# A change to a kernel

A Trainium2 kernel in raw Bass. Each change is traced through the code before it is run; then its result is given, and at the end why.

## The inputs

From the reference program:

~~~python
D_MODEL = 1024
BATCH = 1
SEQ = 256
DEPTH = 2
N_MIXERS = 3
D_FF = 2816
N_SUB = 3
EPS = 1e-6
A_HEADS = 8
A_DK = D_MODEL // A_HEADS
A_DV = D_MODEL // A_HEADS
A_CHUNK = 64
B_HEADS = 8
B_DH = D_MODEL // (2 * B_HEADS)
B_ROT = B_DH // 4
ROPE_THETA = 500000.0
Q_BLOCK = 128
C_WIDTH = 3
N_A = (DEPTH + 2) // N_MIXERS
N_B = (DEPTH + 1) // N_MIXERS
N_C = DEPTH // N_MIXERS
HEAD_DIM = 64
NSA_HEADS = 8
NSA_KV_GROUPS = 2
NSA_HPG = NSA_HEADS // NSA_KV_GROUPS
NSA_WIDTH = NSA_HEADS * HEAD_DIM
KV_WIDTH = NSA_KV_GROUPS * HEAD_DIM
CMP_BLOCK = 32
CMP_STRIDE = 16
CMP_HIDDEN = 128
SEL_BLOCK = 64
SEL_TOPK = 16
WINDOW = 512
GM_GROUPS = 8
GM_CHUNK = 128
GM_WIDTH = GM_GROUPS * HEAD_DIM
N_BRANCH = 2
ROPE_THETA_2 = 10000.0
NEG = -1e30
FORCE = 1e4
IN_SIZES = [NSA_WIDTH, 6 * KV_WIDTH, 3 * NSA_HEADS, 2 * GM_WIDTH, D_MODEL, D_MODEL]
IN_WIDTH = sum(IN_SIZES)
IN_SPLITS = np.cumsum(IN_SIZES)[:-1].tolist()
_drawn_inputs = setup_inputs
def setup_inputs(seed=0):
    out = dict(first_inputs(seed))
    for name, value in second_inputs(seed + 1).items():
        if name != "x":
            out[name + "_2"] = value
    return out
def setup_inputs(seed=0):
    import zlib
    import numpy as np
    out = dict(_drawn_inputs(seed))
    spreads = {}
    factors = {'a_onorm': 4.339,
     'b_qk_g': 5.111,
     'b_subln': 54.256,
     'cmp_pe_2': 52.242,
     'gm_ln_g_2': 61.268,
     'gm_ln_b_2': 69.567,
     'gm_bs_2': 46.308,
     'cmp_w1_2': 3.975,
     'cmp_w2_2': 3.597,
     'ffn_w_in_2': 3.253,
     'ffn_w_out_2': 3.278}
    for name, (base, spread) in spreads.items():
        noise = np.random.default_rng([zlib.crc32(name.encode()), seed]).standard_normal(out[name].shape)
        drawn = base * np.exp(spread * noise) if base else spread * noise
        out[name] = __import__('jax').numpy.asarray(drawn.astype(out[name].dtype))
    for name, factor in factors.items():
        out[name] = (out[name] * factor).astype(out[name].dtype)
    return out
~~~

## The kernel

This version passes the check below. Parts that the changes do not touch are left out, as marked.

~~~python
import math
from contextlib import ExitStack
import concourse.bass as bass
from concourse import mybir
F32 = mybir.dt.float32
F32R = mybir.dt.float32r
I32 = mybir.dt.int32
ACT = mybir.ActivationFunctionType
ALU = mybir.AluOpType
AX = mybir.AxisListType.X
P = 128
S = 256
# ... lines 13 to 15 left out
F = 2816
CF = 256
NF = F // CF
PIECE = 2048
RING = 3
# ... lines 21 to 63 left out
    def next(self, sem, by=1):
        name = label(sem)
        self.n[name] = self.n.get(name, 0) + by
        per = self.per.get(name, 0) if self.i is not None else 0
        return self.i * per + self.n[name] if per else self.n[name]
    def enter(self, i, per):
        self.i, self.per, self.before = i, {label(s): k for s, k in per}, dict(self.n)
# ... lines 71 to 80 left out
def build(nc, T, out, upto=99):
    with ExitStack() as ctx:
        def sb(name, shape, dt=F32):
            return ctx.enter_context(nc.sbuf_tensor(name, shape, dt))
        def sem(name):
            return ctx.enter_context(nc.semaphore(name))
# ... lines 87 to 90 left out
        raw = sb("raw", [P, RING, PIECE])
        wH = sb("wH", [P, RING, PIECE], F32R)
        wL = sb("wL", [P, RING, PIECE], F32R)
# ... lines 94 to 107 left out
        firstH, firstL = ([nc.alloc_sbuf_tensor_at(f"first{part}{q}", [P, PIECE], F32R,
# ... lines 109 to 127 left out
        ang = sb("ang", [P, 2, NT, 8])
        wrap = sb("wrap", [P, 2, NT, 8])
        lam = sb("lam", [P, 8])
        ones = sb("ones", [P, 1])
        st = sb("st", [P, 8])
        rstd = sb("rstd", [P, NT])
        scl = sb("scl", [P, ND])
        gcol = sb("gcol", [P, 2 * ND])
        gT = sb("gT", [2 * ND, P])
        acc = sb("acc", [P, 4])
        ssq = sb("ssq", [P, 2 * NT])
        modf = M[:, 0:2 * D].rearrange("p (t d s) -> p t d s", t=NT, d=ND)
        start_ = [M[:, ARENA - (n + 1) * PIECE:ARENA - n * PIECE] for n in range(START_RING)]
        PT = PY[:, :, :].rearrange("p (t b) (d s) -> p t (b d) s", t=NT, s=P)
        xH2 = xH[:, :, :].rearrange("p (b d) s -> p b (d s)", d=2)
        xL2 = xL[:, :, :].rearrange("p (b d) s -> p b (d s)", d=2)
        ident = cst[:, C_ID:C_ID + P]
        shf = sh[:, :, :, :].rearrange("p a t f -> p (a t f)")
        keys_ = [M[:, n * D:(n + 1) * D] for n in (0, 3)]
        query_ = [M[:, n * D:(n + 1) * D] for n in (1, 4)]
        total_ = query_
        swept_ = [M[:, n * D:(n + 1) * D] for n in (2, 5)]
        keep_ = M[:, 6 * D:7 * D]
        att = M[:, 7 * D:8 * D].rearrange("p (h s) -> p h s", s=P)
        attX = M[:, 8 * D:8 * D + 512].rearrange("p (h s) -> p h s", s=P)
        v_ = M[:, 8 * D + 512:10 * D + 512].rearrange("p (t n) -> p t n", t=NT)
        g_ = M[:, 10 * D + 512:12 * D + 512].rearrange("p (t n) -> p t n", t=NT)
        qk_, sq_ = M[:, 0:D], M[:, D:2 * D]
        qT = M[:, 2 * D:4 * D].rearrange("p (h s) -> p h s", s=S)
        kT = M[:, 4 * D:6 * D].rearrange("p (h s) -> p h s", s=S)
        vB = M[:, 6 * D:8 * D].rearrange("p (t n) -> p t n", t=NT)
        p_ = [M[:, n * D:(n + 1) * D].rearrange("p (m s) -> p m s", s=S) for n in (8, 9)]
        a_ = [M[:, (20 + n) * 512:(21 + n) * 512].rearrange("p (h s) -> p h s", s=S) for n in range(2)]
        aT = [M[:, (22 + n) * 512:(23 + n) * 512] for n in range(2)]
        rot = M[:, 24 * 512:25 * 512].rearrange("p (n t g d) -> p n t g d", n=4, t=NT, g=8)
        on_ = [M[:, n * D:(n + 1) * D] for n in range(NT)]
        v2_ = M[:, 0:512].rearrange("p (b t n) -> p b t n", b=2, t=NT)
        qT2 = M[:, 512:1536].rearrange("p (h s) -> p h s", s=S)
        kT2 = M[:, 1536:2560].rearrange("p (b g s) -> p b g s", b=2, g=2)
        kcT = M[:, 2560:2592].rearrange("p (g n) -> p g n", g=2)
        gates = M[:, 2720:2768].rearrange("p (t h c b) -> p t h c b", t=NT, h=4, c=2)
        pc_ = pcs[:, :].rearrange("p (t h c n) -> p t h c n", t=NT, h=4, c=2)[:, :, :, :, 0:NCMP]
        pcf = pcs[:, :].rearrange("p (m n) -> p m n", n=32)[:, :, 0:NCMP]
        hcv_ = hcv[:, :, :].rearrange("p g (c n) -> p g c n", c=2)[:, :, :, 0:NCMP]
        kd_ = M[:, 3072:4096].rearrange("p (b t g c n) -> p b t g c n", b=2, t=NT, g=2, c=2)
        cT_ = M[:, 4096:4096 + 544].rearrange("p (j n w) -> p j n w", j=2, n=8)
        w1_ = [M[:, 5120:7168], M[:, 8192:10240]]
        rt_ = M[:, 7168:8192]
        a2_ = [M[:, n:n + D].rearrange("p (m s) -> p m s", s=S) for n in (3072, 4096)]
        aT2 = [M[:, n:n + D] for n in (5120, 6144)]
        u_ = M[:, 7168:8192].rearrange("p (t n) -> p t n", t=NT)
        vg_ = M[:, 9216:10240].rearrange("p (t n) -> p t n", t=NT)
        ws_ = M[:, 10240:11264].rearrange("p (g s) -> p g s", s=P)
        yT = M[:, 11264:12288]
        ln_ = M[:, 12288:13312].rearrange("p (a n) -> p a n", a=2)
        cd_ = xn[:, 0, :].rearrange("p (t m c n) -> p t m c n", t=NT, m=4, c=2)
        qr_ = xn[:, 1, :].rearrange("p (t n) -> p t n", t=NT)
        y_ = shf.rearrange("p (t n) -> p t n", t=NT)
        sg_ = [ada[:, n, :].rearrange("p (t n) -> p t n", t=NT) for n in range(2)]
        vb2 = M[:, 12800:13312]
        pec = sb("pec", [P, 2])
        hrow = rt_[:, 512:512 + 2 * P]
        kct = rt_[:, 0:256].rearrange("p (n g d) -> p n g d", n=4, g=2)
        kcd = rt_[:, 256:512].rearrange("p (g c n) -> p g c n", g=2, c=2)
        bn_ = sb("bn_", [P, NT, 6])
        mv_ = sb("mv_", [P, NT, 2])
        C_ = lambda at, n: cst[:, at:at + n]
        cos2 = C_(C_COS, NT * 32).rearrange("p (t n) -> p t n", t=NT)
        sin2 = C_(C_SIN, NT * 32).rearrange("p (t n) -> p t n", t=NT)
        stu = sb("stu", [P, 2, 16])
        causal = cst[:, C_CAUSAL:C_CAUSAL + P]
        st8 = sb("st8", [P, 4, 32])
        GUf = GU[:, :, :].rearrange("p b n -> p (b n)")
        PAf = PY[:, 0:2, :].rearrange("p b n -> p (b n)")
        PBf = PY[:, 2:4, :].rearrange("p b n -> p (b n)")
        PAb, PBb = PY[:, 0:2, :], PY[:, 2:4, :]
        TMf = TM[:, :, :].rearrange("p b n -> p (b n)")
        s_const = sem("s_const")
        s_in = sem("s_in")
        s_late = sem("s_late")
# ... lines 208 to 213 stand in the diff
        s_start = [sem(f"s_start{i}") for i in range(START_RING)]
        s_startfree = sem("s_startfree")
        s_adafree = sem("s_adafree")
        s_dve = sem("s_dve")
        s_act = sem("s_act")
        s_cond = sem("s_cond")
        s_cs = sem("s_cs")
        s_x = sem("s_x")
        s_xs = sem("s_xs")
        s_final = sem("s_final")
        s_up = sem("s_up")
        s_ss = sem("s_ss")
        s_var = sem("s_var")
        s_sd = sem("s_sd")
        s_y = sem("s_y")
        s_xn = sem("s_xn")
        s_xt = sem("s_xt")
        s_modf0 = sem("s_modf0")
        s_modf1 = sem("s_modf1")
        s_xh = sem("s_xh")
        s_xl = sem("s_xl")
        s_scl = sem("s_scl")
        s_gcol = sem("s_gcol")
        s_gt = sem("s_gt")
        s_grow = sem("s_grow")
        s_gd = sem("s_gd")
        s_gb = sem("s_gb")
        s_silu = sem("s_silu")
        s_h = sem("s_h")
        s_ht = sem("s_ht")
        s_hh = sem("s_hh")
        s_hl = sem("s_hl")
        s_out = sem("s_out")
        s_readA = sem("s_readA")
        s_readD = sem("s_readD")
        s_key = sem("s_key")
        s_sigq = sem("s_sigq")
        s_first = sem("s_first")
        s_z = sem("s_z")
        s_gram = sem("s_gram")
        s_sel = sem("s_sel")
        s_o = sem("s_o")
        s_sq = sem("s_sq")
        s_hvar = sem("s_hvar")
        s_hsd = sem("s_hsd")
        s_w1 = sem("s_w1")
        s_gm = sem("s_gm")
        s_gate = sem("s_gate")
        s_cmp = sem("s_cmp")
        s_hc = sem("s_hc")
        s_hrow = sem("s_hrow")
        s_kc = sem("s_kc")
        s_wm = sem("s_wm")
        s_bnv = sem("s_bnv")
        s_bns = sem("s_bns")
        s_vn = sem("s_vn")
        s_sv = sem("s_sv")
        s_yb = sem("s_yb")
        s_cx = sem("s_cx")
        s_ce = sem("s_ce")
        s_pc = sem("s_pc")
        s_trig = sem("s_trig")
        s_trigd = sem("s_trigd")
        s_score = sem("s_score")
        s_scored = sem("s_scored")
        s_max = sem("s_max")
        s_exp = sem("s_exp")
        s_a = sem("s_a")
        s_at = sem("s_at")
        s_aT = sem("s_aT")
        s_merged = sem("s_merged")
        s_on = sem("s_on")
        s_ot = sem("s_ot")
        ADA_FIRST = 4
        MIXER_CHUNKS = (14, 15)
        PHASES = [(l, j) for l in range(4) for j in range(3)][:upto]
        PIECES = [20, 16, 26, 26]
        def ada_turns(l, j):
            if l == 0:
                return (ADA_FIRST, 10) if j == 0 else (16, 10)
# ... lines 294 to 296 left out
        def first_eaten(l):
            return RING + 3 * NF * (2 * l + 1) + sum(PIECES[:l]) + 2
        def after(l, j):
            k = PHASES.index((l, j)) + 1
            return PHASES[k] if k < len(PHASES) else None
        block = ctx.enter_context(nc.Block())
        @block.sync
        def _(sp):
            t = Tally()
            def load(src, words=PIECE):
                slot = t.next("piece") % RING
                sp.wait_ge(s_split, t.next(s_split))
                for g in range(2):
                    half = slice(g * words // 2, (g + 1) * words // 2)
                    sp.dma_start(raw[:, slot, half], src[:, half]).then_inc(s_raw[slot], 16)
# ... lines 312 to 343 left out
            def load_mixer(w, pieces, l):
                at = 0
                for n, (k0, lo, width) in enumerate(pieces):
# ... lines 347 to 358 left out
                for q in range(2):
                    if after(l, 1):
                        load_first(after(l, 1), q)
# ... lines 362 to 385 left out
            def ffn(l, j):
                if (l, j) == PHASES[0]:
# ... lines 388 to 393 left out
                def loop(first, count, with_ada, c=c0):
                    with sp.Fori(0, count) as i:
                        t.enter(i, [(s_split, 3), ("piece", 3), (s_adafree, 2 * with_ada), ("ada", 2 * with_ada)])
# ... lines 397 to 407 left out
                for q, c in enumerate(EARLY):
# ... lines 409 to 415 left out
                    if after(l, j):
                        load_first(after(l, j), q)
# ... lines 418 to 424 left out
                if done < NF - 1:
                    loop(done + 1, NF - 1 - done, 0)
                gate_out(l, j)
                load_down(l, j, NF - 1)
# ... lines 429 to 437 left out
            for l, j in PHASES:
# ... lines 439 to 444 left out
            if len(PHASES) == 12:
# ... lines 446 to 448 left out
            for i in range(NT):
                if len(PHASES) == 12:
                    sp.wait_ge(s_final, i + 1)
                else:
                    sp.wait_ge(s_x, NT * len(PHASES))
                sp.dma_start(out[0, i * P:(i + 1) * P, :], x[:, i, :]).then_inc(s_out, 16)
            sp.wait_ge(s_out, 16 * NT)
        @block.scalar
        def _(act):
            t = Tally(done=RING)
            def cut(words=PIECE, early=0):
                slot, to = t.next("piece") % RING, t.next("weights") % RING
                act.wait_ge(s_raw[slot], t.next(s_raw[slot], 32))
                act.wait_ge(s_eaten, t.next(s_eaten) - early)
                act.activation(wH[:, to, 0:words], raw[:, slot, 0:words], ACT.Copy).then_inc(s_high, 1)
            def cut_last():
                slot = t.next("piece") % RING
                act.wait_ge(s_raw[slot], t.next(s_raw[slot], 32))
                t.next(s_eaten)
                act.activation(lastH[:, :], raw[:, slot, :], ACT.Copy).then_inc(s_high, 1)
            def cut_first(q):
                slot = t.next("piece") % RING
                act.wait_ge(s_raw[slot], t.next(s_raw[slot], 32))
                act.activation(firstH[q][:, :], raw[:, slot, :], ACT.Copy).then_inc(s_high, 1)
# ... lines 473 to 492 left out
            def norm(l, j, before):
                m = (3 * l + j) * 3 * ND
                if before == "mixer":
# ... lines 496 to 500 left out
                if before == "mixer":
# ... lines 502 to 548 left out
            def ffn(l, j, before):
# ... lines 550 to 554 left out
                def turn(q=None):
                    cut()
                    if q is not None:
                        cut_first(q)
# ... lines 559 to 563 left out
                def loop(count):
                    with act.Fori(0, count) as i:
                        t.enter(i, [("piece", 3), ("weights", 3), (s_eaten, 3), ("done", 3), (s_ht, 1)]
# ... lines 567 to 570 left out
                for q, c in enumerate(EARLY):
                    loop(c - 1 - done)
                    turn(q if after(l, j) else None)
                    done = c
                loop(NF - 3 - done)
# ... lines 576 to 588 left out
                if after(l, j):
# ... lines 590 to 620 left out
            def hgrn():
# ... lines 622 to 654 left out
                cut_first(0)
                cut_first(1)
# ... lines 657 to 670 left out
            def diff():
# ... lines 672 to 713 left out
                cut_first(0)
                cut_first(1)
# ... lines 716 to 719 left out
            def nsa(l):
# ... lines 721 to 793 left out
                cut_first(0)
                cut_first(1)
# ... lines 796 to 801 left out
            for l, j in PHASES:
# ... lines 803 to 813 left out
                before = "mixer" if j == 1 else "ffn"
            if len(PHASES) == 12:
# ... lines 816 to 818 left out
        @block.vector
        def _(dve):
            t = Tally(done=RING)
# ... lines 822 to 824 left out
            def cut(words=PIECE):
                slot, to = t.next("piece") % RING, t.next("weights") % RING
                dve.wait_ge(s_high, t.next(s_high))
                dve.tensor_tensor(wL[:, to, 0:words], raw[:, slot, 0:words], wH[:, to, 0:words],
                                  ALU.subtract).then_inc(s_split, 1)
            def cut_last():
                slot = t.next("piece") % RING
                dve.wait_ge(s_high, t.next(s_high))
                dve.tensor_tensor(lastL[:, :], raw[:, slot, :], lastH[:, :], ALU.subtract).then_inc(s_split, 1)
            def cut_first(q):
                slot = t.next("piece") % RING
                dve.wait_ge(s_high, t.next(s_high))
                dve.tensor_tensor(firstL[q][:, :], raw[:, slot, :], firstH[q][:, :], ALU.subtract).then_inc(s_split, 1)
            def products(q, piece, free):
                for b in range(2):
                    w = piece[:, b * D:(b + 1) * D]
# ... lines 841 to 850 left out
                products(q, ada[:, slot, :], s_adafree)
            def ada_store(c, free, count):
                dve.wait_ge(free, count)
                at = 4 * c
                chained(dve.tensor_tensor(mod[:, bass.ds(at, 4)], acc[:, :], bT[:, bass.ds(at, 4)], ALU.add))
            def root(i):
                dve.wait_ge(s_ss, t.next(s_ss))
                dve.tensor_scalar(st[:, 2 + i:3 + i], ssq[:, 2 * i:2 * i + 1], ssq[:, 2 * i + 1:2 * i + 2], EPS,
                                  ALU.add, ALU.add).then_inc(s_var, 1)
                dve.wait_ge(s_sd, t.next(s_sd))
                chained(dve.reciprocal(rstd[:, i:i + 1], st[:, 4 + i:5 + i]))
            def columns(l, j):
                m = (3 * l + j) * 3 * ND
                g = 2 * ND + (3 * l + j) * ND
                dve.scalar_tensor_tensor(scl[:, :], mod[:, m + ND:m + 2 * ND], 1.0, cols[:, g:g + ND],
                                         ALU.add, ALU.mult).then_inc(s_scl, 1)
                dve.wait_ge(s_scl, t.next(s_scl))
            def gate_columns(l, j):
                for k in range(2 if j == 0 else 1):
                    m = (3 * l + j + k) * 3 * ND
                    factor = 1.0 if k else 0.5
                    gate, to = mod[:, m + 2 * ND:m + 3 * ND], gcol[:, k * ND:(k + 1) * ND]
                    if l < 2:
                        ins = dve.tensor_scalar(to, gate, 1.0, factor, ALU.add, ALU.mult)
                    else:
                        ins = dve.tensor_scalar(to, gate, factor, None, ALU.mult)
                ins.then_inc(s_gcol, 1)
            def chunk(c):
                ada_products(0)
                ada_products(1)
                ada_store(c, s_adafree, t.next(s_adafree, 2))
            def output(i, h):
                half = slice(h * 512, (h + 1) * 512)
                chained(dve.tensor_tensor(xn[:, i, half], PY[:, 2 * i + h, :], gB[:, half], ALU.mult))
                dve.tensor_tensor(x[:, i, half], x[:, i, half], xn[:, i, half], ALU.add
                                  ).then_inc(s_x if h else s_xs, 1)
            def outputs_0(before):
                dve.wait_ge(s_gb, t.next(s_gb, 16))
                for h in range(2):
                    dve.wait_ge(s_y, t.next(s_y))
                    output(0, h)
                if before == "ffn":
                    low_tile(1)
            def wait_output_1(before, pieces, h):
                if h:
                    dve.wait_ge(s_eaten, t.next("done"))
                elif before == "ffn":
                    dve.wait_ge(s_y, t.next(s_y))
                    t.next("done", pieces - 1)
                else:
                    dve.wait_ge(s_eaten, t.next("done", pieces - 1))
            def outputs_1(before, pieces):
                for h in range(2):
                    wait_output_1(before, pieces, h)
                    output(1, h)
            def scaled(i):
                for h in range(2):
                    half = slice(h * 512, (h + 1) * 512)
                    dve.tensor_scalar(xn[:, i, half], x[:, i, half], rstd[:, i:i + 1], None, ALU.mult).then_inc(s_xn, 1)
            def boundary(l, j, before, pieces):
                m = (3 * l + j) * 3 * ND
                columns(l, j)
                if before:
                    outputs_0(before)
                    root(0)
                    scaled(0)
                    wait_output_1(before, pieces, 0)
                    output(1, 0)
                for i in range(NT):
                    toks = slice(i * P, (i + 1) * P)
                    def low(b):
                        dve.wait_ge(s_xh, t.next(s_xh))
                        dve.tensor_tensor(xL[:, 2 * b:2 * b + 2, toks], modf[:, i, 2 * b:2 * b + 2, :],
                                          xH[:, 2 * b:2 * b + 2, toks], ALU.subtract).then_inc(s_xl, 1)
                    dve.wait_ge(s_xt, t.next(s_xt))
                    for d in range(4):
                        ins = dve.tensor_scalar(modf[:, i, d, :], PT[:, i, d, :], scl[:, d:d + 1],
                                                mod[:, m + d:m + d + 1], ALU.mult, ALU.add)
                        if d % 2:
                            ins.then_inc(s_modf0, 1)
# ... lines 931 to 941 stand in the diff
                        root(1)
                        scaled(1)
                if before != "ffn":
                    cut()
            def hidden():
                dve.wait_ge(s_silu, t.next(s_silu))
                dve.tensor_tensor(sh[:, 1, :, :], sh[:, 0, :, :], GU[:, :, CF:2 * CF], ALU.mult).then_inc(s_h, 1)
            def hidden_low():
                dve.wait_ge(s_hh, t.next(s_hh))
                dve.tensor_tensor(hL[:, :, :].rearrange("p f s -> p (f s)"), TM[:, 0, :],
                                  hH[:, :, :].rearrange("p f s -> p (f s)"), ALU.subtract).then_inc(s_hl, 1)
            def hidden_tile(i):
                dve.wait_ge(s_silu, t.next(s_silu))
                dve.tensor_tensor(sh[:, 1, i, :], sh[:, 0, i, :], GU[:, i, CF:2 * CF], ALU.mult).then_inc(s_h, 1)
            def low_tile(i):
                dve.wait_ge(s_hh, t.next(s_hh))
                toks = slice(i * P, (i + 1) * P)
                dve.tensor_tensor(hLt[:, :, :] if i else hL[:, :, toks],
                                  TM[:, 0, :].rearrange("p (f s) -> p f s", f=2)[:, :, toks],
                                  hHt[:, :, :] if i else hH[:, :, toks], ALU.subtract).then_inc(s_hl, 1)
            def ffn(l, j):
                hidden_tile(0)
                hidden_tile(1)
                if (l, j) == (1, 2):
                    dve.wait_ge(s_cs, 2)
                c0, turns = ada_turns(l, j)
                def turn(c, with_ada, q=None):
                    cut()
                    if with_ada:
                        ada_products(0)
                        ada_products(1)
                        t.next(s_adafree, 2)
                    if q is not None:
                        cut_first(q)
                    hidden_low()
                    cut()
                    cut()
                    hidden()
                    if with_ada:
                        ada_store(c, s_adafree, t.next(s_adafree, 0))
                def loop(first, count, with_ada):
                    with dve.Fori(0, count) as i:
                        per = [("piece", 3), ("weights", 3), (s_high, 3), (s_silu, 1), (s_hh, 1)]
                        if with_ada:
                            per += [("ada", 2), (s_dve, 1), (s_adafree, 2)] + [(s, 16) for s in s_ada]
                        t.enter(i, per)
                        turn(c0 + first - 1 + i, with_ada)
                    t.leave(count)
                done = 0
                for q, c in enumerate(EARLY):
                    loop(done + 1, c - 1 - done, turns > 0)
                    if (l, j) == (1, 0):
                        (angles_reduced if q else lambda_and_positions)()
                    turn(c0 + c - 1, turns > 0, q if after(l, j) else None)
                    done = c
                loop(done + 1, NF - 3 - done, turns > 0)
                gate_columns(l, j)
                loop(NF - 2, 1, turns == NF - 1)
                cut()
                if turns == NF - 1:
                    chunk(c0 + NF - 2)
                cut()
                hidden_low()
                cut_last()
                hidden_tile(0)
                if after(l, j):
                    cut()
                low_tile(0)
                hidden_tile(1)
            def head_rstd(groups, width, sq):
                dve.wait_ge(s_sq, t.next(s_sq))
                chained(dve.tensor_reduce(st8[:, 2, 0:groups], sq, AX, ALU.add))
                dve.tensor_scalar(st8[:, 0, 0:groups], st8[:, 2, 0:groups], 1.0 / width, EPS,
                                  ALU.mult, ALU.add).then_inc(s_hvar, 1)
                dve.wait_ge(s_hsd, t.next(s_hsd))
                chained(dve.reciprocal(st8[:, 3, 0:groups], st8[:, 1, 0:groups]))
                return st8[:, 3, 0:groups]
            def low_out(dst, src, high):
                dve.wait_ge(s_xh, t.next(s_xh))
                dve.tensor_tensor(dst, src, high, ALU.subtract).then_inc(s_xl, 1)
# ... lines 1022 to 1075 left out
            def hgrn():
# ... lines 1077 to 1125 left out
                cut_first(0)
# ... lines 1127 to 1130 left out
            def low_group(grp):
                dve.wait_ge(s_xh, t.next(s_xh))
                d = slice(4 * grp, 4 * grp + 4)
                dve.scalar_tensor_tensor(xL[:, d, :].rearrange("p (b d) s -> p b (d s)", d=2),
                                         TM[:, :, :] if grp else PAb, subln,
                                         xH[:, d, :].rearrange("p (b d) s -> p b (d s)", d=2),
                                         ALU.mult, ALU.subtract).then_inc(s_xl, 1)
# ... lines 1138 to 1160 left out
            def lambda_last():
                dve.wait_ge(s_trigd, 1)
                chained(dve.tensor_tensor(lam[:, 4:5], lam[:, 3:4], lam[:, 2:3], ALU.subtract))
                chained(dve.tensor_scalar(lam[:, 5:6], lam[:, 4:5], LAMBDA_INIT, None, ALU.subtract))
# ... lines 1165 to 1190 left out
            def rotate(x1, x2, cos, sin, y1, y2, tmp):
# ... lines 1192 to 1195 left out
                dve.tensor_tensor(y1, tmp[0], tmp[1], ALU.subtract)
                return dve.tensor_tensor(y2, tmp[2], tmp[3], ALU.add)
            def diff():
# ... lines 1199 to 1204 left out
                for c in range(4):
# ... lines 1206 to 1212 left out
                    dve.sem_inc(s_readD, 1)
# ... lines 1214 to 1239 left out
                cut_first(0)
# ... lines 1241 to 1264 left out
            def nsa(l):
# ... lines 1266 to 1275 left out
                dve.sem_inc(s_readD, 1)
# ... lines 1277 to 1289 left out
                dve.sem_inc(s_readD, 1)
# ... lines 1291 to 1297 left out
                dve.sem_inc(s_readD, 1)
# ... lines 1299 to 1328 left out
                for i in range(NT):
                    ins = dve.tensor_scalar(vg_[:, i, :], vg_[:, i, :], mv_[:, i, 0:1], mv_[:, i, 1:2],
                                            ALU.subtract, ALU.mult)
# ... lines 1332 to 1345 left out
                dve.tensor_tensor(pcf, pcf, spread(0), ALU.subtract).then_inc(s_cx, 1)
# ... lines 1347 to 1371 left out
                low_out(xL[:, 4:8, :].rearrange("p d s -> p (d s)"), yT, xH[:, 4:8, :].rearrange("p d s -> p (d s)"))
                cut()
                def second(h):
                    for i in range(NT):
                        chained(dve.tensor_tensor(y_[:, i, :], PY[:, 2 * i + 1 - h, :],
                                                  sg_[1][:, i, h * 512:(h + 1) * 512], ALU.mult))
                def merged(h):
                    cols_h = slice(h * 512, (h + 1) * 512)
                    chained(dve.tensor_tensor(xn[:, :, cols_h], (TM if h else GU)[:, :, :], sg_[0][:, :, cols_h],
                                              ALU.mult))
                    dve.tensor_tensor(xn[:, :, cols_h], xn[:, :, cols_h], y_, ALU.add).then_inc(s_merged, 1)
                def low_half(h, src):
                    d = slice(4 * h, 4 * h + 4)
                    low_out(xL[:, d, :].rearrange("p d s -> p (d s)"), src, xH[:, d, :].rearrange("p d s -> p (d s)"))
                dve.wait_ge(s_eaten, t.next("done", 13))
                second(1)
                low_half(0, GUf)
                cut()
                cut()
                dve.wait_ge(s_eaten, t.next("done", 2))
                merged(1)
                dve.wait_ge(s_merged, t.next(s_merged))
                second(0)
                low_half(1, TMf)
                cut()
                dve.wait_ge(s_eaten, t.next("done", 1))
                merged(0)
                cut()
                low_half(0, TMf)
                cut()
                cut_first(0)
                t.next(s_merged)
                t.next(s_readA, 5)
            def out_norm(grp):
                by_head = lambda a: a.rearrange("p (g n) -> p g n", n=P)
                factor = head_rstd(8, P, by_head(xn[:, 0, :]))
                if grp == 0:
                    dve.wait_ge(s_readA, t.next(s_readA, 3))
                dve.tensor_tensor(by_head(on_[grp]), by_head(GUf if grp else on_[0]),
                                  bc(factor.unsqueeze(2), [P, 8, P]), ALU.mult).then_inc(s_on, 1)
            chained(dve.memset(hcv[:, :, :], 0.0))
            chained(dve.memset(vcb[:, :, :], 0.0))
            chained(dve.memset(pcs[:, :], 0.0))
            dve.memset(ones[:, :], 1.0).then_inc(s_ones, 1)
            dve.sem_inc(s_split, RING)
            dve.sem_inc(s_adafree, ADA_RING)
            t.next(s_adafree, ADA_RING)
            dve.wait_ge(s_cs, 1)
            dve.wait_ge(s_const, N_CONST * 16)
            for c in range(ADA_FIRST):
                start_products(0)
                start_products(1)
                ada_store(c, s_startfree, 2 * c + 2)
                if c > 1:
                    root(c - 2)
                    scaled(c - 2)
            before, pieces = None, 0
            for l, j in PHASES:
                if before is None:
                    cut()
                    cut()
                boundary(l, j, before, pieces)
                if j != 1:
                    ffn(l, j)
                elif l == 0:
                    hgrn()
                elif l == 1:
                    diff()
                else:
                    nsa(l)
                before = "mixer" if j == 1 else "ffn"
                pieces = 3 * NF if j != 1 else PIECES[l] - (22 if l > 1 else 0)
            outputs_0(before)
            if len(PHASES) == 12:
                dve.wait_ge(s_late, 16 * (N_LATE + 1))
                fg = ln_.rearrange("p a n -> p (a n)")
            for i in range(NT):
                if i == 1:
                    outputs_1(before, pieces)
                if len(PHASES) == 12:
# ... lines 1452 to 1457 stand in the diff
            def times_three(outs, aH, aL, wh, wl, first, last):
                n = len(outs)
                for i in range(n):
                    pe.matmul(outs[i], aH, wh[i], start=first, stop=False)
                for i in range(n):
                    pe.matmul(outs[i], aH, wl[i], start=False, stop=False)
                for i in range(n):
                    ins = pe.matmul(outs[i], aL, wh[i], start=False, stop=last)
                return ins
            def turn_x(i):
                for d in range(ND):
                    if d % 4 == 0:
                        pe.wait_ge(s_xn, t.next(s_xn))
                    ins = pe.transpose(PT[:, i, d, :], xn[:, i, d * P:(d + 1) * P], ident)
                    if d % 4 == 3:
                        ins.then_inc(s_xt, 1)
            def norm_and_first(before, by_tile=False):
                if before is None:
                    turn_x(0)
                    slots = [t.next("piece") % RING for _ in range(2)]
                    high, low = ([w[:, slot, :] for slot in slots] for w in (wH, wL))
                else:
                    high, low = ([w[:, :] for w in part] for part in (firstH, firstL))
                for i in range(NT):
                    toks = slice(i * P, (i + 1) * P)
                    for d in range(ND):
                        if i == 0 and d % 4 == 0 and before != "ffn":
                            pe.wait_ge(s_split, t.next(s_split))
                        if d % 2 == 0:
                            pe.wait_ge(s_xl, t.next(s_xl))
                        q, b = d // 4, slice(d % 4 * 512, (d % 4 + 1) * 512)
                        ins = times_three([GU[:, i, :]], xH[:, d, toks], xL[:, d, toks], [high[q][:, b]],
                                          [low[q][:, b]], d == 0, d == ND - 1)
                        if i == 1 and d % 4 == 3:
                            ins.then_inc(s_eaten, 1)
                        if by_tile and i == 0 and d == ND - 1:
                            ins.then_inc(s_up, 1)
                        if i == 0 and d == 5:
                            turn_x(1)
            def up(q):
                by_token([GU[:, i, :] for i in range(NT)], q)
            def turn_hidden():
                for i in range(NT):
                    for f in range(2):
                        ins = pe.transpose(TM[:, 0, f * S + i * P:f * S + (i + 1) * P],
                                           sh[:, 1, i, f * P:(f + 1) * P], ident)
                ins.then_inc(s_ht, 1)
            def down_tile(i, slot, first):
                for f in range(2):
                    a = slice(i * P, (i + 1) * P)
                    halves = [slice(f * D + h * 512, f * D + (h + 1) * 512) for h in range(2)]
                    ins = times_three([PY[:, 2 * i + h, :] for h in range(2)], hH[:, f, a], hL[:, f, a],
                                      [wH[:, slot, b] for b in halves], [wL[:, slot, b] for b in halves],
                                      first and f == 0, False)
                return ins
            def down(first):
                slot = t.next("piece") % RING
                pe.wait_ge(s_split, t.next(s_split))
                pe.wait_ge(s_hl, t.next(s_hl))
                down_tile(0, slot, first)
                down_tile(1, slot, first).then_inc(s_eaten, 1)
            def down_last(i, h):
                a = slice(i * P, (i + 1) * P)
                for f in range(2):
                    b = slice(f * D + h * 512, f * D + (h + 1) * 512)
                    ins = times_three([PY[:, 2 * i + h, :]], hHt[:, f, :] if i else hH[:, f, a],
                                      hLt[:, f, :] if i else hL[:, f, a], [lastH[:, b]],
                                      [lastL[:, b]], False, f == 1)
                ins.then_inc(s_eaten if i and h else s_y, 1)
            def turn_tile(i):
                for f in range(2):
                    ins = pe.transpose(TM[:, 0, f * S + i * P:f * S + (i + 1) * P], sh[:, 1, i, f * P:(f + 1) * P], ident)
                ins.then_inc(s_ht, 1)
            def ffn(l, j, before):
                norm_and_first(before, True)
                def turn(early=False):
                    pe.wait_ge(s_h, t.next(s_h))
                    up(0)
                    turn_hidden()
                    up(1)
                    if early:
                        t.next(s_split)
                    down(False)
                def loop(count):
                    with pe.Fori(0, count) as i:
                        t.enter(i, [("piece", 3), (s_split, 3), (s_h, 1), (s_hl, 1)])
                        turn()
                    t.leave(count)
                slot = t.next("piece") % RING
                pe.wait_ge(s_split, t.next(s_split))
# ... lines 1548 to 1555 left out
                for c in EARLY:
                    loop(c - 1 - done)
                    turn(bool(after(l, j)))
                    done = c
                loop(NF - 3 - done)
# ... lines 1561 to 1571 left out
                ups, downs = t.next("piece") % RING, t.next("piece") % RING
                pe.wait_ge(s_split, t.next(s_split))
                token_tile(GU[:, 0, :], 1, ups, 0).then_inc(s_up, 1)
                pe.wait_ge(s_split, t.next(s_split))
# ... lines 1576 to 1580 left out
                pe.wait_ge(s_split, t.next(s_split))
# ... lines 1582 to 1589 left out
                if after(l, j):
# ... lines 1591 to 1599 left out
            def by_token(banks, q, width=512, tiles=(0, ND - 1)):
                slot = t.next("piece") % RING
                pe.wait_ge(s_split, t.next(s_split))
# ... lines 1603 to 1616 left out
            def by_channel(banks, q):
                slot = t.next("piece") % RING
                pe.wait_ge(s_split, t.next(s_split))
# ... lines 1620 to 1622 left out
            def project_last(q, tiles=(0, ND - 1)):
                slots = [t.next("piece") % RING for _ in range(2)]
                for i in range(NT):
                    for h in range(2):
                        bank = PY[:, 2 * i + h, :]
                        if i == 0:
                            pe.wait_ge(s_split, t.next(s_split))
# ... lines 1630 to 1666 left out
            def hgrn():
                norm_and_first("ffn")
                B = [PY[:, i, :] for i in range(NT)]
                def open_piece():
                    slot = t.next("piece") % RING
                    pe.wait_ge(s_split, t.next(s_split))
# ... lines 1673 to 1756 left out
            def diff():
# ... lines 1758 to 1770 left out
                for u in range(8):
# ... lines 1772 to 1780 left out
                    if u < 4:
                        if u % 2 == 0:
                            slot = t.next("piece") % RING
                            pe.wait_ge(s_split, t.next(s_split))
# ... lines 1785 to 1834 left out
            def nsa(l):
# ... lines 1836 to 1911 left out
                slot = t.next("piece") % RING
                pe.wait_ge(s_split, t.next(s_split))
# ... lines 1914 to 1959 left out
                slot = t.next("piece") % RING
                pe.wait_ge(s_split, t.next(s_split))
# ... lines 1962 to 1972 left out
            pe.sem_inc(s_eaten, RING)
            pe.wait_ge(s_const, N_CONST * 16)
            before = None
            for l, j in PHASES:
# ... lines 1977 to 1984 left out
                before = "mixer" if j == 1 else "ffn"
# ... lines 1986 to 2011 left out
def kernel(**inputs):
# ... lines 2013 to 2027 left out
    def packed(w, pieces):
        rows = w.reshape(ND, P, -1)
        return _np.concatenate([rows[k0:k0 + 4, :, lo:lo + width].transpose(1, 0, 2).reshape(P, 4 * width)
                                for k0, lo, width in pieces], axis=1)
    given["up_w"] = _np.ascontiguousarray(both("ffn_wi", "ffn_w_in_2").reshape(4, 2, 2, 4, P, 2, NF, CF).transpose(
        0, 1, 2, 6, 4, 3, 5, 7)).reshape(4, 2, 2, NF, P, PIECE)
    given["down_w"] = _np.ascontiguousarray(both("ffn_wo", "ffn_w_out_2").reshape(4, 2, NF, 2, P, D).transpose(
        0, 1, 2, 4, 3, 5)).reshape(4, 2, NF, P, PIECE)
# ... lines 2036 to 2052 left out
~~~

## The check

Each version is built for the chip and then run in the instruction-level simulator with its race detector on. The run must end, and the outputs must be finite and agree with the reference within bounds. A version can fail by a data race, a semaphore race, a deadlock, NaN or inf, wrong values, a read of memory that it has not written, or a refusal by the build. The simulator fills memory that was never written with NaN and refuses most reads of bytes that still belong to an earlier tile.

## Change 1, to the kernel above

~~~diff
--- before.py
+++ after.py
@@ -208,6 +208,7 @@
         s_ones = sem("s_ones")
         s_raw = [sem(f"s_raw{i}") for i in range(RING)]
         s_high = sem("s_high")
+        s_fl = sem("s_fl")
         s_split = sem("s_split")
         s_eaten = sem("s_eaten")
         s_ada = [sem(f"s_ada{i}") for i in range(ADA_RING)]
@@ -931,11 +932,14 @@
                     t.next(s_xt)
                     low(0)
                     low(1)
-                    if before == "mixer" and i == 0:
-                        cut_first(1)
                     if before and i == 0:
                         wait_output_1(before, pieces, 1)
                         output(1, 1)
+                    if before == "mixer" and i == 0:
+                        t.next("piece")
+                        t.next(s_high)
+                        dve.wait_ge(s_fl, t.next(s_fl))
+                        dve.sem_inc(s_split, 1)
                     low(2)
                     low(3)
                     if before and i == 0:
@@ -1452,6 +1456,14 @@
                     root(i)
                     dve.scalar_tensor_tensor(x[:, i, :], x[:, i, :], rstd[:, i:i + 1], fg, ALU.mult, ALU.mult
                                              ).then_inc(s_final, 1)
+        @block.gpsimd
+        def _(pool):
+            for l, j in PHASES:
+                if j == 1 and after(l, j):
+                    pieces = 3 * NF * (2 * l + 1) + sum(PIECES[:l + 1])
+                    pool.wait_ge(s_high, pieces + 2)
+                    pool.tensor_tensor(firstL[1][:, :], raw[:, (pieces + 2) % RING, :], firstH[1][:, :], ALU.subtract
+                                       ).then_inc(s_fl, 1)
         @block.tensor
         def _(pe):
             t = Tally(s_split=RING)
~~~

### Trace

1. The diff, in order.
 - Hunk 1 adds semaphore `s_fl`.
 - Hunk 2, in DVE `boundary`, removes `cut_first(1)` for `before == "mixer"`, i = 0. After `output(1, 1)` it adds two tally steps, a wait on `s_fl` and `dve.sem_inc(s_split, 1)`.
 - Hunk 3 adds a gpsimd stream. Per mixer it waits on `s_high`, computes `firstL[1] = raw[slot] - firstH[1]`, and increments `s_fl`.

2. Hunk 1: the name is defined before every block. The printed list plus one stays below the 256 semaphores on the core that the Trainium skill's overview gives, of which some are reserved.

3. Does the Pool's literal count name the right piece? `Tally.next` adds first and then returns, so the k-th piece uses slot k % 3, and DVE's k-th cut waits for `s_high` >= k.
 - With NF = 11, DVE in phase (0,0) makes 2 cuts, 1 in `boundary`, then 3 in each of 9 turns (27), then `cut`, `cut`, `cut_last`. That is 33 = 3*NF.
 - Two `cut_first` calls at EARLY and the closing `cut()` belong to the mixer's 20 pieces.
 - The first piece q=1 of phase (0,2) is therefore number 33 + 20 + 2 = 55.
 - The Pool computes `pieces = 33*1 + 20 = 53`, waits for 55, and reads slot 55 % 3 = 1.
 - DVE formerly used `t.next("piece") % RING` at 55, also slot 1.

4. The other trips. l=1: 99 + 36 = 135, so wait 137, slot 2. l=2: 165 + 62 = 227, wait 229, slot 1. l=3: 231 + 88 = 319, wait 321, slot 0. `first_eaten(l)` uses the same sum of 3*NF blocks and PIECES, so the bookkeeping agrees. In SP, `load_first` for q = 0, 1 stands after the loop over mixer pieces, so both firsts follow all of them.

5. Is the Pool operand data complete at that wait? ACT makes one `s_high` increment per piece, each attached to its activation. Count 55 means that the activation writing `firstH[1]` has finished, and ACT itself waited on `s_raw[slot]` for both halves. Raw and firstH are both written.

6. Can either be overwritten while the Pool reads? SP reloads a raw slot only behind `sp.wait_ge(s_split, ...)`. With the initial RING increments, the reload of slot 1 by piece 58 needs split 55 to have been counted. That count now comes from `dve.sem_inc(s_split, 1)`, behind the wait on `s_fl`, which the Pool op raises on completion. The next write of `firstH[1]` is several pieces later on the same chain. Closed by the `s_fl` wait.

7. Does PE read `firstL[1]` too early? In `norm_and_first`, i = 0, d = 4 waits for the next `s_split`. It is met only after Pool completion, `s_fl`, and the DVE increment. The order is transitive.

8. `sem_inc` is a sequencer operation. The Trainium skill on PSUM warns that such an increment waits only for dispatch of earlier engine instructions, so two riders need testing.
 - Could it overtake the increment of `cut_first(0)`, so that PE's d = 0 wait is met falsely? Between them, `columns` issues an op with `s_scl` and waits on it. `outputs_0` and `root` then wait through `chained` ops and `s_sd`. The skill states that the VectorE queue is strict FIFO, and `cut_first(0)` lies before that wait. Count 54 has landed.
 - Does anyone rely on split 55 to know that `output(1, 1)` is finished? PE's next write to PY banks 2 and 3 is `turn_x(1)` after d = 5, and it waits on `s_xn` from `scaled(1)`. That op stands behind `output(1, 1)` and `root(1)`, which waits on `s_ss` and `s_sd`. The reads of `xL` have their own `s_xl`. No rider remains in the printed lines.

9. Does moving the release behind `wait_output_1(before, pieces, 1)` make a cycle? That wait needs `s_eaten` for the last mixer piece, raised by PE in its output projection. PE reaches d = 4 of the norm only after that projection, which needs splits up to 53 only. ACT makes both first cuts inside the mixer, so `s_high` 55 needs nothing from this point of DVE. Piece 55 goes into a slot freed by split 52. There is no cycle.

10. Pairing of `s_fl`: the Pool makes one increment for each l with `after(l, 1)`, values 1 to 4. DVE waits once in each boundary with `before == "mixer"`, which is phase (l, 2), also 1 to 4. None of these lies inside a `Fori`. Truncated phases drop both sides together.

11. DVE tally: the piece and `s_high` counts still advance once, so the following `cut()` has k = 56 in slot 2. "weights" is untouched, as in the old `cut_first`.

12. Does the Pool write collide with an older access of `firstL[1]`? PE read it in the mixer's opening norm, and DVE wrote it at EARLY in the ffn. DVE's cut of piece 52 was needed before raw 55 could load, and it lies long after the EARLY write. PE's reads ended before the mixer's later pieces were eaten, and ACT's cuts wait on `s_eaten`. The later DVE write in ffn (l,2) follows the `s_fl` wait.

13. `firstL` comes from `alloc_sbuf_tensor_at`, and its address is on a left-out line. If it overlays mixer scratch, the Pool, no longer behind all DVE work, might write before DVE's last use. The Pool starts only after ACT wrote the sibling `firstH[1]` and DVE cut piece 52. In `nsa`, DVE work after the matching cut names TM, xH, xL, `raw`, `wH`, `wL`, `firstH[0]` and `firstL[0]`, not `M`. For `hgrn` and `diff` the deciding lines are left out. The printed lines show no conflict.

14. Legality: all three operands are SBUF, [128, 2048], starting at partition 0. The Trainium skill on GPSIMD describes elementwise `tensor_tensor` and bars PSUM. The work is slower and shares ports with DVE, which costs time only. Each core reads partitions that ACT, not another Pool core, wrote.

15. Forecast: the counts, slots and handoffs agree on all four mixers. The riskiest new access is the Pool write of `firstL[1]` outside DVE order. It is closed toward its reader by `dve.wait_ge(s_fl, ...)` before `dve.sem_inc(s_split, 1)`, and toward older users by `s_high`. The residual risk is the unseen overlay of `firstL`. A pass is expected.

Verdict before the run: it passes the check (chance of passing: 75 in 100).

### Result

The version passed the check. It also gave the right result on a Trainium2 chip.

## Why change 1 passed

A near version failed with a data race:

~~~text
RaceCondition: Single-core race (core 0)
WRITE(raw) without proper synchronization with prior op READ(raw) which is Pool instruction #6, but this WRITE is only synchronized with Pool instructions through #4. The current op is SDMA packets on HWDGE queue of SP (qSPDynamicHW) engines 0,1,2,3,4,5,6,7,8,9,10,11,12,13,14,15 (#157 on engine 0).
Prior Instruction I-8626 :  PL TensorTensor wait:S[s_high]>=55 out=[dt.float32r@firstL1_52_set:[[2048, 128], [1, 2048]]] in=[dt.float32@raw_set:[[6144, 128], [1, 2048]], dt.float32r@firstH1_50_set:[[2048, 128], [1, 2048]]] op=AluOpType.subtract  update:S[s_fl]++1
[cut]
~~~

From that version to this one:

~~~diff
--- before.py
+++ after.py
@@ -1463,5 +1463,5 @@
                     pieces = 3 * NF * (2 * l + 1) + sum(PIECES[:l + 1])
                     pool.wait_ge(s_high, pieces + 2)
-                    pool.tensor_tensor(firstL[1][:, :], raw[:, (pieces + 1) % RING, :], firstH[1][:, :], ALU.subtract
+                    pool.tensor_tensor(firstL[1][:, :], raw[:, (pieces + 2) % RING, :], firstH[1][:, :], ALU.subtract
                                        ).then_inc(s_fl, 1)
         @block.tensor
~~~

The change is safest or weakest at the raw slot that Pool reads. SP reloads a slot only after `sp.wait_ge(s_split, t.next(s_split))`, with RING = 3 initial increments, so piece 57 needs piece 54 released and piece 58 needs piece 55 released.

Piece 54 is released by DVE's `cut_first(0)`, which knows nothing of Pool. Piece 55 is released only by `dve.sem_inc(s_split, 1)` behind `dve.wait_ge(s_fl, t.next(s_fl))`, and `s_fl` is attached to the Pool op. Pool must therefore read slot 55 % 3 = 1, which is `(pieces + 2) % RING` with `pieces` = 53.

The near version had `(pieces + 1) % RING`, slot 54 % 3 = 0. Its message names exactly that pair: the Pool TensorTensor waiting for `s_high`>=55 reads `raw`, and an SP DMA write is ordered with Pool only through #4. The `s_fl` handoff stood there too but guarded slot 1, not slot 0. It would also subtract the high part of one piece from another.

The deciding rule, a slot whose last reader is an engine instruction may be reloaded only after that reader's completion reaches the loader, comes from the code's semaphores and the message. The Trainium skill on PSUM supplies the completion half: updates attached to an engine instruction fire when it completes.

The trace in hindsight. The forecast was right. Step 3 decided it by matching `pieces + 2` to piece 55 in slot 1, and step 6 by tying the reload at piece 58 to the `s_fl` wait.

The counts hold on recount: 33 + 20 + 2 = 55, and the later waits 137, 229 and 321 give slots 2, 1 and 0. Two side remarks are inexact. Step 4 says that `first_eaten(l)` uses the same sum, but it takes `sum(PIECES[:l])` and adds RING, while the Pool takes `sum(PIECES[:l + 1])`. Step 14 says that ACT wrote what each Pool core reads, but ACT wrote only `firstH[1]`; `raw` was written by the SP DMAs. Neither changes the forecast.

Step 13 left the overlay of `firstL` open because its address is on left-out lines; the simulator pass shows no conflict there, and the chip gave the right result. Step 9 leaned on PE projection lines that are partly left out; the run ended, so no cycle exists. Steps 12 and 13 treated `hgrn` and `diff` without their full bodies.

To carry over. When a ring read moves to another engine with a hand-computed piece number, check that the slot index and the semaphore count name the same piece, and that this piece's release, not a neighbour's, waits for the new reader's completion.
